# A change to a kernel

A Trainium2 kernel in Tile for eight cores. Each change is traced through the code before it is run; then its result is given, and at the end why.

## The reference

~~~python
import math
import jax, jax.numpy as jnp
from jax import lax
import numpy as np
D_MODEL = 1024
BATCH = 1
SEQ = 1024
DEPTH = 1
N_ATTN_HEADS = 4
ATTN_HEAD_DIM = 64
ATTN_V_DIM = 2 * ATTN_HEAD_DIM
ATTN_QK_WIDTH = N_ATTN_HEADS * 2 * ATTN_HEAD_DIM
ATTN_WIDTH = N_ATTN_HEADS * ATTN_V_DIM
ROPE_THETA = 10000.0
Q_BLOCK = 128
CONV_WIDTH = 512
CONV_SIZE = 3
PEER_HEADS = 8
PEER_N_KEYS = 128
PEER_N_EXPERTS = PEER_N_KEYS * PEER_N_KEYS
PEER_HALF_DIM = 128
PEER_TOPK = 16
TOKEN_CHUNK = 128
NORM_EPS = 1e-6
IN_SIZES = (ATTN_QK_WIDTH, ATTN_QK_WIDTH, ATTN_WIDTH, CONV_WIDTH, CONV_WIDTH, CONV_WIDTH, D_MODEL, D_MODEL)
IN_WIDTH = 2 * ATTN_QK_WIDTH + ATTN_WIDTH + 3 * CONV_WIDTH + 2 * D_MODEL
kernel_name = "hybrid_diffattn_shortconv_peer_block"
def rmsnorm(x, w):
    xf = x.astype(jnp.float32)
    y = xf * lax.rsqrt(jnp.mean(xf * xf, axis=-1, keepdims=True) + NORM_EPS)
    return (y * w.astype(jnp.float32)).astype(x.dtype)
def rope_tables(seq, dim):
    inv_freq = 1.0 / (ROPE_THETA ** (jnp.arange(0, dim, 2, dtype=jnp.float32) / dim))
    ang = jnp.arange(seq, dtype=jnp.float32)[:, None] * inv_freq[None, :]
    ang = jnp.concatenate([ang, ang], axis=-1)
    return jnp.cos(ang), jnp.sin(ang)
def apply_rope(t, cos, sin):
    half = t.shape[-1] // 2
    t1, t2 = t[..., :half], t[..., half:]
    rot = jnp.concatenate([-t2, t1], axis=-1)
    c = cos[None, :, None, None, :].astype(t.dtype)
    s = sin[None, :, None, None, :].astype(t.dtype)
    return t * c + rot * s
def diff_attention(q, k, v, lam):
    b, s, h, _, dh = q.shape
    scale = 1.0 / math.sqrt(dh)
    nb = s // Q_BLOCK
    qb = jnp.moveaxis(q.reshape(b, nb, Q_BLOCK, h, 2, dh), 1, 0)
    def block(qblk):
        sc = jnp.einsum('bqhmd,bkhmd->bhmqk', qblk, k).astype(jnp.float32) * scale
        p = jax.nn.softmax(sc, axis=-1)
        diff = p[:, :, 0] - lam * p[:, :, 1]
        return jnp.einsum('bhqk,bkhe->bqhe', diff.astype(v.dtype), v)
    out = lax.map(block, qb)
    return jnp.moveaxis(out, 0, 1).reshape(b, s, h, v.shape[-1])
def short_conv(z, conv_w):
    c = z.shape[-1]
    return lax.conv_general_dilated(
        z, conv_w.reshape(CONV_SIZE, 1, c).astype(z.dtype), window_strides=(1,),
        padding=((CONV_SIZE // 2, CONV_SIZE // 2),),
        dimension_numbers=('NWC', 'WIO', 'NWC'), feature_group_count=c)
def mixer_block(xn, w_in, lq1, lk1, lq2, lk2, subln_w, conv_w, w_pa, w_pb, w_o, cos, sin, lambda_init):
    b, s, _ = xn.shape
    proj = xn @ w_in
    offs, acc = [], 0
    for sz in IN_SIZES[:-1]:
        acc += sz
        offs.append(acc)
    q, k, v, bg, cg, xc, ga, gb = jnp.split(proj, offs, axis=-1)
    q = apply_rope(q.reshape(b, s, N_ATTN_HEADS, 2, ATTN_HEAD_DIM), cos, sin)
    k = apply_rope(k.reshape(b, s, N_ATTN_HEADS, 2, ATTN_HEAD_DIM), cos, sin)
    v = v.reshape(b, s, N_ATTN_HEADS, ATTN_V_DIM)
    lam = (jnp.exp(jnp.sum(lq1.astype(jnp.float32) * lk1.astype(jnp.float32)))
           - jnp.exp(jnp.sum(lq2.astype(jnp.float32) * lk2.astype(jnp.float32))) + lambda_init)
    attn = diff_attention(q, k, v, lam)
    attn = rmsnorm(attn, subln_w) * (1.0 - lambda_init)
    y_attn = attn.reshape(b, s, ATTN_WIDTH) @ w_pa
    y_conv = (bg * short_conv(cg * xc, conv_w)) @ w_pb
    merged = jax.nn.sigmoid(ga) * y_attn + jax.nn.sigmoid(gb) * y_conv
    return merged @ w_o
def peer_ffn(hn, w_query, sub_keys, expert_u, expert_v):
    b, s, d = hn.shape
    chunks = hn.reshape(-1, TOKEN_CHUNK, d)
    def chunk(xc):
        c = xc.shape[0]
        q = (xc @ w_query).reshape(c, PEER_HEADS, 2, PEER_HALF_DIM)
        sc = jnp.einsum('chpd,hpnd->chpn', q, sub_keys).astype(jnp.float32)
        s1, i1 = lax.top_k(sc[:, :, 0], PEER_TOPK)
        s2, i2 = lax.top_k(sc[:, :, 1], PEER_TOPK)
        cand = (s1[..., :, None] + s2[..., None, :]).reshape(c, PEER_HEADS, PEER_TOPK * PEER_TOPK)
        cidx = (i1[..., :, None] * PEER_N_KEYS + i2[..., None, :]).reshape(c, PEER_HEADS, PEER_TOPK * PEER_TOPK)
        top, pos = lax.top_k(cand, PEER_TOPK)
        eidx = jnp.take_along_axis(cidx, pos, axis=-1)
        g = jax.nn.softmax(top, axis=-1)
        u = expert_u[eidx]
        a = jax.nn.gelu(jnp.einsum('chkd,cd->chk', u, xc), approximate=False)
        vv = expert_v[eidx]
        return jnp.einsum('chk,chkd->cd', (g.astype(a.dtype) * a), vv)
    out = lax.map(chunk, chunks)
    return out.reshape(b, s, d)
def setup_float32(seed: int = 0) -> dict:
    key = jax.random.key(0)
    ks = jax.random.split(key, 20)
    f32 = jnp.float32
    n = lambda k, shape, sc: jax.random.normal(k, shape, f32) * sc
    return {
        "x": n(ks[0], (BATCH, SEQ, D_MODEL), 1.0),
        "attn_norm_w": 1.0 + n(ks[1], (DEPTH, D_MODEL), 0.01),
        "w_in": n(ks[2], (DEPTH, D_MODEL, IN_WIDTH), D_MODEL ** -0.5),
        "lambda_q1": n(ks[3], (DEPTH, ATTN_HEAD_DIM), 0.1),
        "lambda_k1": n(ks[4], (DEPTH, ATTN_HEAD_DIM), 0.1),
        "lambda_q2": n(ks[5], (DEPTH, ATTN_HEAD_DIM), 0.1),
        "lambda_k2": n(ks[6], (DEPTH, ATTN_HEAD_DIM), 0.1),
        "subln_w": 1.0 + n(ks[7], (DEPTH, ATTN_V_DIM), 0.01),
        "conv_w": n(ks[8], (DEPTH, CONV_SIZE, CONV_WIDTH), CONV_SIZE ** -0.5),
        "w_proj_attn": n(ks[9], (DEPTH, ATTN_WIDTH, D_MODEL), ATTN_WIDTH ** -0.5),
        "w_proj_conv": n(ks[10], (DEPTH, CONV_WIDTH, D_MODEL), CONV_WIDTH ** -0.5),
        "w_out": n(ks[11], (DEPTH, D_MODEL, D_MODEL), D_MODEL ** -0.5),
        "ffn_norm_w": 1.0 + n(ks[12], (DEPTH, D_MODEL), 0.01),
        "w_query": n(ks[13], (DEPTH, D_MODEL, PEER_HEADS * 2 * PEER_HALF_DIM), D_MODEL ** -0.5),
        "sub_keys": n(ks[14], (DEPTH, PEER_HEADS, 2, PEER_N_KEYS, PEER_HALF_DIM), PEER_HALF_DIM ** -0.5),
        "expert_u": n(ks[15], (DEPTH, PEER_N_EXPERTS, D_MODEL), D_MODEL ** -0.5),
        "expert_v": n(ks[16], (DEPTH, PEER_N_EXPERTS, D_MODEL), PEER_HEADS ** -0.5),
        "final_norm_w": 1.0 + n(ks[17], (D_MODEL,), 0.01),
    }
def reference_float32(x, attn_norm_w, w_in, lambda_q1, lambda_k1, lambda_q2, lambda_k2, subln_w, conv_w,
              w_proj_attn, w_proj_conv, w_out, ffn_norm_w, w_query, sub_keys, expert_u, expert_v,
              final_norm_w):
    cos, sin = rope_tables(x.shape[1], ATTN_HEAD_DIM)
    h = x
    for l in range(DEPTH):
        lambda_init = 0.8 - 0.6 * math.exp(-0.3 * l)
        xn = rmsnorm(h, attn_norm_w[l])
        h = h + mixer_block(xn, w_in[l], lambda_q1[l], lambda_k1[l], lambda_q2[l], lambda_k2[l],
                            subln_w[l], conv_w[l], w_proj_attn[l], w_proj_conv[l], w_out[l],
                            cos, sin, lambda_init)
        hn = rmsnorm(h, ffn_norm_w[l])
        h = h + peer_ffn(hn, w_query[l], sub_keys[l], expert_u[l], expert_v[l])
    return rmsnorm(h, final_norm_w)
_drawn_inputs = setup_float32
def setup_float32(seed=0):
    import zlib
    import numpy as np
    out = dict(_drawn_inputs(seed))
    spreads = {}
    factors = {'attn_norm_w': 2.833,
     'lambda_q1': 12.741,
     'lambda_q2': 64.0,
     'subln_w': 40.488,
     'ffn_norm_w': 28.192,
     'final_norm_w': 33.034,
     'lambda_k1': 3.14}
    for name, (base, spread) in spreads.items():
        noise = np.random.default_rng([zlib.crc32(name.encode()), seed]).standard_normal(out[name].shape)
        drawn = base * np.exp(spread * noise) if base else spread * noise
        out[name] = __import__('jax').numpy.asarray(drawn.astype(out[name].dtype))
    for name, factor in factors.items():
        out[name] = (out[name] * factor).astype(out[name].dtype)
    return out
def setup_inputs():
    return {k: jnp.asarray(v).astype(jnp.bfloat16) for k, v in setup_float32(0).items()}
def reference(**inputs):
    out = reference_float32(**{k: v.astype(jnp.float32) for k, v in inputs.items()})
    return jax.tree.map(lambda v: v.astype(jnp.bfloat16), out)
~~~

## The kernel

This version passes the check below.

~~~python
import numpy as np
import concourse.bass as bass
from concourse import mybir
BF = mybir.dt.bfloat16
F16 = mybir.dt.float16
F32 = mybir.dt.float32
FR = mybir.dt.float32r
U32 = mybir.dt.uint32
ALU = mybir.AluOpType
ACTF = mybir.ActivationFunctionType
AX = mybir.AxisListType
GRP = [list(range(8))]
CORES = ("core_a", "core_b", "hbm")
def input_shard_spec():
    return {"expert_u": (None, CORES, None), "expert_v": (None, CORES, None)}
def _tables():
    inv = 1.0 / (10000.0 ** (np.arange(0, 64, 2, dtype=np.float32) / np.float32(64)))
    ang = np.arange(1024, dtype=np.float32)[:, None] * inv[None, :].astype(np.float32)
    ang = np.concatenate([ang, ang], axis=-1).astype(np.float32)
    c, s = np.cos(ang).T, np.sin(ang).T
    c2 = np.concatenate([c * 0.125, c], 0).astype(np.float32)
    s2 = np.concatenate([s * 0.125, s], 0).astype(np.float32)
    sign = np.where((np.arange(128) % 64) < 32, -1.0, 1.0).astype(np.float32)
    s2 = s2 * sign[:, None]
    perm = np.zeros((128, 128), np.float32)
    for p in range(128):
        perm[p ^ 32, p] = 1.0
    ident = np.eye(128, dtype=np.float32)
    iota16 = np.repeat(np.arange(128, dtype=np.float32)[:, None], 16, 1).reshape(-1)
    iotar = np.repeat(np.arange(16, dtype=np.float32), 128)
    sel = np.zeros((128, 240), np.float32)
    for p in range(128):
        sel[p, 112 + p % 16] = 1.0
    return c2, s2, perm, ident, iota16, iotar, sel
def kernel(tc, ins, outs):
    nc = tc.nc
    c2, s2, perm_np, ident_np, iota16_np, iotar_np, sel_np = _tables()
    out = outs[0]
    d_c = nc.inline_tensor(c2.astype(np.float16), name="tabc")
    d_s = nc.inline_tensor(s2.astype(np.float16), name="tabs")
    d_perm = nc.inline_tensor(perm_np, name="tabperm")
    d_id = nc.inline_tensor(ident_np, name="tabid")
    d_small = nc.inline_tensor(np.broadcast_to(np.concatenate([iota16_np, iotar_np])[None], (128, 4096)).copy(), name="tabiota")
    d_sel = nc.inline_tensor(sel_np, name="tabsel")
    pid = nc.sync.partition_id()
    pida = nc.scalar.partition_id()
    persist = tc.alloc_tile_pool(name="persist", bufs=1, side="left")
    uT = persist.tile([128, 8, 2048], BF, name="uT")
    keysT = persist.tile([128, 16, 128], BF, name="keysT")
    hnTs = persist.tile([128, 8, 128], F16, name="hnTs")
    h_sb = persist.tile([128, 1024], F32, name="h_sb")
    x_own = persist.tile([128, 1024], BF, name="x_own")
    idf = persist.tile([128, 128], F32, name="idf")
    idh = persist.tile([128, 128], F16, name="idh")
    sel = persist.tile([128, 240], BF, name="sel")
    fwr = persist.tile([128, 1024], BF, name="fwr")
    fnr = persist.tile([128, 1024], BF, name="fnr")
    eps = persist.tile([128, 1], F32, name="eps")
    small = persist.tile([128, 64], F32, name="small")
    lamt = persist.tile([128, 4, 64], BF, name="lamt")
    subw = persist.tile([128, 1], BF, name="subw")
    nc.vector.memset(eps[:], 1e-6)
    mhalf = persist.tile([128, 1], F32, name="mhalf")
    nc.vector.memset(mhalf[:], -0.5)
    post = tc.alloc_tile_pool(name="post", bufs=1, side="left")
    wts = tc.alloc_tile_pool(name="wts", bufs=1, side="left")
    wpa = wts.tile([128, 4, 1024], BF, name="wpa")
    wpb = wts.tile([128, 4, 1024], BF, name="wpb")
    wout = wts.tile([128, 8, 1024], BF, name="wout")
    inp = tc.alloc_tile_pool(name="inp", bufs=1, side="left")
    attn = tc.alloc_tile_pool(name="attn", bufs=1, side="right")
    ps = tc.alloc_tile_pool(name="ps1", bufs=1, space=bass.MemoryType.PSUM)
    def pst(nm, tag, shape=(128, 512), dt=F32):
        return ps.tile(list(shape), dt, name=nm, tag=tag, bufs={"s": 3, "pj": 2, "st": 2, "mr": 1}[tag])
    def HS(hf):
        return slice(hf * 512, (hf + 1) * 512)
    xT = inp.tile([128, 8, 1024], BF, name="xT")
    w16 = inp.tile([128, 8, 768], F16, name="w16")
    wb = w16[:].bitcast(BF)
    anw = inp.tile([128, 8], BF, name="anw")
    ropec = inp.tile([128, 1024], F16, name="ropec")
    ropes = inp.tile([128, 1024], F16, name="ropes")
    permr = inp.tile([128, 128], FR, name="permr")
    ones = inp.tile([128, 128], BF, name="ones")
    cwb = attn.tile([128, 3], BF, name="cwb")
    x0 = ins["x"][0]
    wv = ins["w_in"][0].rearrange("(k p) c -> p k c", p=128)
    def wload(eng, off, base, n, idx):
        eng.dma_start(out=wb[:, :, off:off + n], in_=wv[:, :, bass.ds(base + idx * n, n)])
    with tc.manual_schedule(engines={mybir.EngineType.SP, mybir.EngineType.Activation}):
        with nc.allow_non_contiguous_dma(reason="small"):
            nc.scalar.dma_start(out=anw[:], in_=ins["attn_norm_w"][0].rearrange("(k p) -> p k", p=128))
        wload(nc.scalar, 0, 0, 64, pida)
        wload(nc.scalar, 64, 512, 64, pida)
        nc.scalar.dma_start(out=permr[:].bitcast(F32), in_=d_perm[:, :])
        for k in range(8):
            nc.sync.dma_start_transpose(out=xT[:, k, :], in_=x0[:, k * 128:(k + 1) * 128])
        wload(nc.sync, 128, 1024, 128, pid // 2)
        nc.sync.dma_start(out=ropec[:], in_=d_c[:, :])
        nc.sync.dma_start(out=ropes[:], in_=d_s[:, :])
        nc.sync.dma_start(out=idf[:], in_=d_id[:, :])
        wload(nc.sync, 256, 1536, 64, pid)
        wload(nc.sync, 320, 2048, 64, pid)
        wload(nc.sync, 448, 2560, 64, pid)
        with nc.allow_non_contiguous_dma(reason="small"):
            nc.sync.dma_start(out=cwb[64:128, :], in_=ins["conv_w"][0].rearrange("j c -> c j")[bass.ds(pid * 64, 64), :])
        wload(nc.sync, 512, 3072, 128, pid)
        wload(nc.sync, 640, 4096, 128, pid)
        for k in range(8):
            nc.sync.dma_start_transpose(out=uT[:, k, :], in_=ins["expert_u"][0][:, k * 128:(k + 1) * 128])
        nc.sync.dma_start_transpose(out=keysT[:].rearrange("p a b -> p (a b)"),
                                    in_=ins["sub_keys"][0].rearrange("h q n d -> (h q n) d"))
        for i, nm in enumerate(["lambda_q1", "lambda_k1", "lambda_q2", "lambda_k2"]):
            nc.sync.dma_start(out=lamt[:, i, :], in_=ins[nm][0:1, :].to_broadcast([128, 64]))
        with nc.allow_non_contiguous_dma(reason="small"):
            nc.sync.dma_start(out=subw[:], in_=ins["subln_w"][0].rearrange("(p o) -> p o", o=1))
        nc.sync.dma_start(out=wpa[:], in_=ins["w_proj_attn"][0].rearrange("(k p) n -> p k n", p=128))
        for R in range(8):
            nc.sync.dma_start(out=wpb[16 * R:16 * R + 16], in_=ins["w_proj_conv"][0][64 * R:64 * R + 64, :].rearrange("(c i) n -> i c n", i=16))
        nc.sync.dma_start(out=x_own[:], in_=x0[bass.ds(pid * 128, 128), :])
        nc.sync.dma_start(out=wout[:], in_=ins["w_out"][0].rearrange("(k p) n -> p k n", p=128))
        nc.sync.dma_start(out=fwr[:], in_=ins["ffn_norm_w"][0:1, :].to_broadcast([128, 1024]))
        nc.sync.dma_start(out=fnr[:], in_=ins["final_norm_w"].rearrange("(o n) -> o n", o=1).to_broadcast([128, 1024]))
    nc.vector.memset(ones[:], 1.0 / 1024)
    nc.gpsimd.memset(w16[:, :, 384:448], 0.0)
    def wscale(eng, a, b):
        eng.tensor_tensor(out=w16[:, :, a:b], in0=wb[:, :, a:b], in1=anw[:].unsqueeze(2).to_broadcast([128, 8, b - a]), op=ALU.mult)
    PT = attn.tile([128, 8, 1024], F16, name="PT")
    PTb = PT[:].bitcast(BF)
    ssp = [pst("ssp", "pj") for _ in range(2)]
    qkp = [pst("qkp", "s") for _ in range(2)]
    wscale(nc.vector, 0, 128)
    for k in range(8):
        xsq = PTb[:, k, :]
        if k in (1, 3, 5):
            nc.scalar.activation(xsq, xT[:, k, :], ACTF.Square)
        else:
            nc.vector.tensor_tensor(out=xsq, in0=xT[:, k, :], in1=xT[:, k, :], op=ALU.mult)
        for hf in range(2):
            nc.tensor.matmul(ssp[hf][:], lhsT=ones[:], rhs=PTb[:, k, HS(hf)], start=(k == 0), stop=(k == 7))
        for hf in range(2):
            nc.tensor.matmul(qkp[hf][:], lhsT=w16[:, k, 0:128], rhs=xT[:, k, HS(hf)], start=(k == 0), stop=(k == 7))
    Rb = attn.tile([128, 1024], F32, name="Rb")
    def t1(nm, dt=F32):
        return attn.tile([128, 1024], dt, name=nm, tag="t1", bufs=4)
    sse = t1("sse")
    tq = t1("tq", FR)
    uq = t1("uq")
    wq_ = t1("wq_")
    qT = attn.tile([128, 1024], FR, name="qT")
    kT = attn.tile([128, 1024], FR, name="kT")
    Rm = attn.tile([128, 1024], F32, name="Rm")
    o128 = attn.tile([128, 1], F32, name="o128")
    rc = attn.tile([128, 8], F32, name="rc")
    vaug = attn.tile([128, 8, 130], F16, name="vaug")
    nc.gpsimd.memset(kT[64:65, :].bitcast(F32), -1.0)
    nc.gpsimd.memset(vaug[:, :, 128:130], 1.0)
    nc.gpsimd.memset(o128[:], 1.0 / 128)
    with tc.manual_schedule(engines={mybir.EngineType.PE, mybir.EngineType.DVE, mybir.EngineType.Pool}):
        wscale(nc.vector, 128, 256)
        for hf in range(2):
            nc.scalar.activation(sse[:, HS(hf)], ssp[hf][:], ACTF.Ln, bias=eps[:], scale=1.0)
        for hf in range(2):
            nc.scalar.activation(Rb[:, HS(hf)], sse[:, HS(hf)], ACTF.Exp, scale=-0.5)
        vps = [pst("vp", "s"), pst("vp", "mr")]
        for hf in range(2):
            for i in range(4):
                for k in range(8):
                    nc.tensor.matmul(vps[hf][:, i * 128:(i + 1) * 128], lhsT=xT[:, k, hf * 512 + i * 128:hf * 512 + (i + 1) * 128], rhs=w16[:, k, 128:256],
                                     start=(k == 0), stop=(k == 7))
        wscale(nc.vector, 256, 384)
        nc.vector.tensor_copy(idh[:], idf[:])
        rots = []
        for hf in range(2):
            nc.vector.tensor_tensor(out=tq[:, HS(hf)], in0=qkp[hf][:], in1=Rb[:, HS(hf)], op=ALU.mult)
            rot = pst("rot", "st")
            nc.tensor.matmul(rot[:], lhsT=permr[:], rhs=tq[:, HS(hf)], start=True, stop=True)
            nc.gpsimd.tensor_tensor(out=uq[:, HS(hf)], in0=tq[:, HS(hf)].bitcast(F32), in1=ropec[:, HS(hf)], op=ALU.mult)
            rots.append(rot)
        rcp = pst("rcp", "s")
        for i in range(8):
            nc.tensor.matmul(rcp[:, i:i + 1], lhsT=Rb[:, i * 128:(i + 1) * 128], rhs=o128[:], start=True, stop=True)
        nc.scalar.copy(rc[:], rcp[:, 0:8])
        for hf in range(2):
            nc.vector.tensor_tensor(out=wq_[:, HS(hf)], in0=rots[hf][:], in1=ropes[:, HS(hf)], op=ALU.mult)
            nc.vector.tensor_tensor(out=kT[0:64, HS(hf)], in0=uq[64:128, HS(hf)], in1=wq_[64:128, HS(hf)], op=ALU.add)
            nc.vector.tensor_tensor(out=qT[0:64, HS(hf)], in0=uq[0:64, HS(hf)], in1=wq_[0:64, HS(hf)], op=ALU.add)
        wscale(nc.gpsimd, 448, 512)
        nc.gpsimd.tensor_copy(Rm[0:64, :], Rb[0:64, :])
        nc.gpsimd.tensor_tensor(out=Rm[64:128, :], in0=Rb[64:128, :], in1=Rb[64:128, :], op=ALU.mult)
        wscale(nc.gpsimd, 512, 640)
        wscale(nc.gpsimd, 640, 768)
    for hf in range(2):
        for i in range(4):
            nc.scalar.activation(vaug[:, hf * 4 + i, 0:128], vps[hf][:, i * 128:(i + 1) * 128], ACTF.Copy, scale=rc[:, hf * 4 + i:hf * 4 + i + 1])
    mz = attn.tile([128, 8, 65], BF, name="mz")
    nc.gpsimd.memset(mz[:], 0.0)
    m2 = attn.tile([128, 8, 2], F32, name="m2")
    o_sb = attn.tile([128, 8, 128], F16, name="o_sb")
    def rowmax(hf):
        bs = slice(4 * hf, 4 * hf + 4)
        for i in range(4 * hf, 4 * hf + 4):
            for kh in range(2):
                sp = pst("sp", "s")
                nc.tensor.matmul(sp[:], lhsT=qT[0:64, i * 128:(i + 1) * 128], rhs=kT[0:64, HS(kh)], start=True, stop=True)
                nc.vector.reduce_max(m2[:, i, kh:kh + 1], sp[:], axis=AX.X)
        nc.vector.tensor_tensor(out=mz[:, bs, 64:65], in0=m2[:, bs, 0:1], in1=m2[:, bs, 1:2], op=ALU.max)
        mrow = pst("mrow", "mr")
        for i in range(4 * hf, 4 * hf + 4):
            nc.tensor.matmul(mrow[0:65, (i % 4) * 128:(i % 4 + 1) * 128], lhsT=mz[:, i, :], rhs=idh[:], start=True, stop=True)
        nc.scalar.copy(qT[64:65, HS(hf)], mrow[64:65, :])
    def expst(hf):
        for j in range(8):
            stp = pst("stp", "st")
            nc.tensor.matmul(stp[:], lhsT=kT[0:65, j * 128:(j + 1) * 128], rhs=qT[0:65, HS(hf)], start=True, stop=True)
            nc.scalar.activation(PT[:, j, HS(hf)], stp[:], ACTF.Exp)
    def pv(hf):
        for i in range(4 * hf, 4 * hf + 4):
            op_ = pst("op_", "s")
            for j in range(8):
                nc.tensor.matmul(op_[:, 0:129], lhsT=PT[:, j, i * 128:(i + 1) * 128], rhs=vaug[:, j, 0:129], start=(j == 0), stop=(j == 7))
            ri = attn.tile([128, 1], F32, name="ri", bufs=2)
            nc.vector.reciprocal(ri[:], op_[:, 128:129])
            nc.vector.tensor_scalar(out=o_sb[:, i, :], in0=op_[:, 0:128], scalar1=ri[:], scalar2=None, op0=ALU.mult)
    def proj(a, b, hf):
        p = pst("pj", "pj")
        for k in range(8):
            nc.tensor.matmul(p[:], lhsT=w16[:, k, a:b], rhs=xT[:, k, HS(hf)], start=(k == 0), stop=(k == 7))
        return p
    O = post.tile([128, 8, 128], F16, name="O")
    cvr = post.tile([128, 4, 128], F16, name="cvr")
    thr = post.tile([128, 2, 8, 128], F16, name="thr")
    bps = [proj(256, 384, hf) for hf in range(2)]
    rowmax(0)
    bc = t1("bc")
    z = attn.tile([128, 1028], FR, name="z")
    nc.gpsimd.memset(z[:, 0:1].bitcast(F32), 0.0)
    nc.gpsimd.memset(z[:, 1025:1028].bitcast(F32), 0.0)
    nc.gpsimd.memset(z[0:64, 1:1025].bitcast(F32), 0.0)
    dg = attn.tile([128, 3, 128], FR, name="dg")
    nc.gpsimd.memset(dg[:].bitcast(F32), 0.0)
    cwf = attn.tile([128, 3], F32, name="cwf")
    nc.gpsimd.tensor_copy(cwf[64:128, :], cwb[64:128, :])
    for j in range(3):
        nc.gpsimd.tensor_scalar(out=dg[64:128, j, 0:64], in0=idf[64:128, 64:128], scalar1=cwf[64:128, j:j + 1], scalar2=None, op0=ALU.mult)
    for hf in range(2):
        nc.vector.tensor_tensor(out=bc[:, HS(hf)], in0=bps[hf][:], in1=Rm[:, HS(hf)], op=ALU.mult)
        p = proj(384, 512, hf)
        nc.vector.tensor_tensor(out=z[64:128, 1 + hf * 512:513 + hf * 512], in0=p[64:128, :], in1=bc[64:128, HS(hf)], op=ALU.mult)
    rowmax(1)
    expst(0)
    pv(0)
    expst(1)
    pv(1)
    with tc.collective(replica_groups=GRP, shared_outs=[O[:]], sems=1, stream="o") as cc:
        n0 = cc.remote_dma_broadcast_einops(O[:], o_sb[:], remote_sem=cc.sems[0], rearrange="R p S e -> S p R e")
        cc.wait_inc(cc.sems[0], n0, acquire=[O[:]])
    lp = post.tile([128, 2, 64], F32, name="lp")
    nc.gpsimd.tensor_tensor(out=lp[:], in0=lamt[:, 0::2, :], in1=lamt[:, 1::2, :], op=ALU.mult)
    nc.vector.reduce_sum(small[:, 0:2], lp[:], axis=AX.X)
    nc.scalar.activation(small[:, 2:4], small[:, 0:2], ACTF.Exp)
    nc.vector.tensor_tensor(out=small[:, 4:5], in0=small[:, 3:4], in1=small[:, 2:3], op=ALU.subtract)
    nc.vector.tensor_scalar(out=small[:, 5:6], in0=small[:, 4:5], scalar1=-0.2, scalar2=None, op0=ALU.add)
    subs = post.tile([128, 1], F32, name="subs")
    nc.vector.tensor_scalar(out=subs[:], in0=subw[:], scalar1=0.8, scalar2=None, op0=ALU.mult)
    th = attn.tile([128, 2, 1024], F16, name="th")
    cv = attn.tile([64, 1024], F16, name="cv")
    tg = [t1("tg") for g in range(2)]
    def gate(g, hf):
        p = proj(512 + 128 * g, 640 + 128 * g, hf)
        nc.vector.tensor_tensor(out=tg[g][:, HS(hf)], in0=p[:], in1=Rb[:, HS(hf)], op=ALU.mult)
        nc.scalar.activation(th[:, g, HS(hf)], tg[g][:, HS(hf)], ACTF.Tanh, scale=0.5)
    def gsend_th(g):
        with tc.collective(replica_groups=GRP, shared_outs=[thr[:, g]], sems=1, stream="g") as cc:
            n0 = cc.remote_dma_broadcast_einops(thr[:, g], th[:, g, :].rearrange("p (s t) -> p s t", s=8), remote_sem=cc.sems[0], rearrange="R p S t -> S p R t")
            cc.wait_inc(cc.sems[0], n0, acquire=[thr[:, g]])
    with tc.manual_schedule(engines={mybir.EngineType.PE, mybir.EngineType.DVE, mybir.EngineType.Activation}):
        gate(1, 0)
        gate(1, 1)
        gsend_th(1)
        for hf in range(2):
            cvp = pst("cvp", "pj")
            for j in range(3):
                nc.tensor.matmul(cvp[:], lhsT=dg[:, j, :], rhs=z[:, hf * 512 + j:hf * 512 + j + 512], start=(j == 0), stop=(j == 2))
            nc.vector.scalar_tensor_tensor(out=cv[:, HS(hf)], in0=cvp[0:64, :], scalar=1.0 / 16, in1=bc[0:64, HS(hf)], op0=ALU.mult, op1=ALU.mult)
        with tc.collective(replica_groups=GRP, shared_outs=[cvr[:]], sems=1, stream="g") as cc:
            n0 = cc.remote_dma_broadcast_einops(cvr[:], cv[:].rearrange("p (s t) -> p s t", s=8), remote_sem=cc.sems[0], rearrange="R (c i) S t -> S (R i) c t", sizes={"c": 4})
            cc.wait_inc(cc.sems[0], n0, acquire=[cvr[:]])
        gate(0, 0)
        dif = post.tile([128, 4, 128], F32, name="dif")
        nc.vector.scalar_tensor_tensor(out=dif[:], in0=O[:, 1::2, :], scalar=small[:, 5:6], in1=O[:, 0::2, :], op0=ALU.mult, op1=ALU.add)
        dsq = post.tile([128, 4, 128], F32, name="dsq", tag="mh", bufs=2)
        nc.vector.scalar_tensor_tensor(out=dsq[:], in0=dif[:], scalar=1.0 / 128, in1=dif[:], op0=ALU.mult, op1=ALU.mult)
        nc.vector.reduce_sum(small[:, 8:12], dsq[:], axis=AX.X)
        nc.vector.tensor_scalar(out=small[:, 12:16], in0=small[:, 8:12], scalar1=1e-6, scalar2=None, op0=ALU.add)
        gate(0, 1)
        nc.gpsimd.tensor_tensor(out=small[:, 16:20], in0=small[:, 12:16], in1=mhalf[:].to_broadcast([128, 4]), op=ALU.pow)
        gsend_th(0)
        at16 = post.tile([128, 4, 128], F16, name="at16")
        nc.vector.tensor_tensor(out=at16[:], in0=dif[:], in1=small[:, 16:20].unsqueeze(2).to_broadcast([128, 4, 128]), op=ALU.mult)
        atp = pst("atp", "st", (128, 4, 128), F16)
        for k in range(4):
            nc.tensor.transpose(atp[:, k, :], at16[:, k, :], idh[:])
        atT = post.tile([128, 4, 128], F16, name="atT")
        nc.vector.tensor_scalar(out=atT[:], in0=atp[:], scalar1=subs[:], scalar2=None, op0=ALU.mult)
        yb = post.tile([128, 1024], F32, name="yb")
        yaps = []
        for hf in range(2):
            yap = pst("yap", "s")
            for r in range(4):
                for k in range(4):
                    nc.tensor.matmul(yap[:, r * 128:(r + 1) * 128], lhsT=wpa[:, k, hf * 512 + r * 128:hf * 512 + (r + 1) * 128], rhs=atT[:, k, :], start=(k == 0), stop=(k == 3))
            yaps.append(yap)
        for hf in range(2):
            ycp = pst("ycp", "pj")
            for r in range(4):
                for k in range(4):
                    nc.tensor.matmul(ycp[:, r * 128:(r + 1) * 128], lhsT=wpb[:, k, hf * 512 + r * 128:hf * 512 + (r + 1) * 128], rhs=cvr[:, k, :], start=(k == 0), stop=(k == 3))
            nc.vector.scalar_tensor_tensor(out=yb[:, HS(hf)], in0=thr[:, 1].rearrange("p r t -> p (r t)")[:, HS(hf)], scalar=1.0, in1=ycp[:], op0=ALU.add, op1=ALU.mult)
        mg = post.tile([128, 8, 128], F16, name="mg")
        for hf in range(2):
            sl = HS(hf)
            mgt = post.tile([128, 512], F32, name="mgt", tag="mh", bufs=2)
            nc.vector.scalar_tensor_tensor(out=mgt[:], in0=thr[:, 0].rearrange("p r t -> p (r t)")[:, sl], scalar=1.0, in1=yaps[hf][:], op0=ALU.add, op1=ALU.mult)
            nc.vector.scalar_tensor_tensor(out=mg[:, hf * 4:hf * 4 + 4, :].rearrange("p r t -> p (r t)"), in0=mgt[:], scalar=1.0 / 16, in1=yb[:, sl], op0=ALU.mult, op1=ALU.add)
        junk = post.tile([128, 512], BF, name="junk")
        hps = [pst("hp", "st"), pst("hp", "st")]
        for rh in range(2):
            for hf in range(2):
                for r in range(4 * rh, 4 * rh + 4):
                    nc.tensor.matmul(hps[hf][:], lhsT=mg[:, r, :], rhs=wout[:, r, HS(hf)], start=(r == 0), stop=(r == 7))
        for hf in range(2):
            nc.vector.scalar_tensor_tensor(out=h_sb[:, HS(hf)], in0=hps[hf][:], scalar=8.0, in1=x_own[:, HS(hf)], op0=ALU.mult, op1=ALU.add)
            nc.scalar.activation(junk[:], h_sb[:, HS(hf)], ACTF.Square, scale=1.0 / 32, accum_out=small[:, 20 + hf:21 + hf])
        nc.vector.tensor_scalar(out=small[:, 23:24], in0=small[:, 20:21], scalar1=small[:, 21:22], scalar2=1e-6, op0=ALU.add, op1=ALU.add)
        nc.gpsimd.tensor_tensor(out=small[:, 22:23], in0=small[:, 23:24], in1=mhalf[:], op=ALU.pow)
        hn16 = post.tile([128, 1024], F16, name="hn16")
        for hf in range(2):
            nc.vector.scalar_tensor_tensor(out=hn16[:, HS(hf)], in0=h_sb[:, HS(hf)], scalar=small[:, 22:23], in1=fwr[:, HS(hf)], op0=ALU.mult, op1=ALU.mult)
            hnp = pst("hnp", "s", (128, 4, 128), F16)
            for k in range(4):
                nc.tensor.transpose(hnp[:, k, :], hn16[:, (hf * 4 + k) * 128:(hf * 4 + k + 1) * 128], idh[:])
            nc.scalar.copy(hnTs[:, hf * 4:hf * 4 + 4, :], hnp[:])
    inp.release()
    wts.release()
    post.release()
    attn.release()
    ps.release()
    wvp = tc.alloc_tile_pool(name="wvp", bufs=1, side="right", reuse_waits="tile")
    wqs = wvp.tile([128, 8, 2048], BF, name="wqs", tag="wv")
    hnT = wvp.tile([128, 8, 8, 128], F16, name="hnT", tag="hnT")
    with tc.collective(replica_groups=GRP, shared_outs=[hnT[:]], sems=1) as cc:
        n0 = cc.remote_dma_broadcast_einops(hnT[:], hnTs[:], remote_sem=cc.sems[0], repeat="R p k t -> S p R k t")
        cc.wait_inc(cc.sems[0], n0, acquire=[hnT[:]])
    for q4 in range(4):
        nc.sync.dma_start(out=wqs[:, :, q4 * 512:(q4 + 1) * 512], in_=ins["w_query"][0].rearrange("(k p) n -> p k n", p=128)[:, :, q4 * 512:(q4 + 1) * 512])
    ffn = tc.alloc_tile_pool(name="ffn", bufs=1, side="left", reuse_waits="tile")
    iota16 = ffn.tile([128, 128, 16], BF, name="iota16")
    iotar = ffn.tile([128, 16, 16, 8], BF, name="iotar")
    nc.gpsimd.dma_start(out=iota16[:].rearrange("p a b -> p (a b)"), in_=d_small[:, 0:2048])
    nc.gpsimd.dma_start(out=iotar[:].rearrange("p a b c -> p (a b c)"), in_=d_small[:, 2048:4096])
    nc.gpsimd.dma_start(out=sel[:], in_=d_sel[:, :])
    A = ffn.tile([128, 16, 1024], BF, name="A")
    psU = tc.alloc_tile_pool(name="psU", bufs=1, space=bass.MemoryType.PSUM, reuse_waits="tile")
    psS = tc.alloc_tile_pool(name="psS", bufs=1, space=bass.MemoryType.PSUM, reuse_waits="tile")
    gat = tc.alloc_tile_pool(name="gat", bufs=1, side="left", reuse_waits="tile")
    qTp = gat.tile([128, 16, 128], F16, name="qTp")
    sps = psS.tile([128, 16, 128], F32, name="sps")
    for q4 in range(4):
        qp = psU.tile([128, 512], F32, name="qp", tag="o%d" % (q4 % 2), bufs=2)
        for m in range(4):
            hpi = q4 * 4 + m
            for k in range(8):
                nc.tensor.matmul(qp[:, m * 128:(m + 1) * 128], lhsT=wqs[:, k, hpi * 128:(hpi + 1) * 128], rhs=hnTs[:, k, :], start=(k == 0), stop=(k == 7))
        nc.scalar.copy(qTp[:, q4 * 4:q4 * 4 + 4, :].rearrange("p a b -> p (a b)"), qp[:, 0:512])
        for m in range(4):
            hpi = q4 * 4 + m
            nc.tensor.matmul(sps[:, hpi, :], lhsT=qTp[:, hpi, :], rhs=keysT[:, hpi, :], start=True, stop=True)
    V = wvp.tile([128, 16, 1024], BF, name="V", tag="wv")
    for a4 in range(4):
        nc.sync.dma_start(out=V[:, a4 * 4:a4 * 4 + 4, :], in_=ins["expert_v"][0].rearrange("(a p) n -> p a n", p=128)[:, a4 * 4:a4 * 4 + 4, :])
    s1 = gat.tile([128, 16, 128], F32, name="s1")
    vv = gat.tile([128, 16, 16], F32, name="vv")
    ix = gat.tile([128, 16, 16], U32, name="ix")
    for q4 in range(4):
        hs = range(q4 * 4, q4 * 4 + 4)
        for i in hs:
            nc.vector.max(out=vv[:, i, 0:8], in_=sps[:, i, :])
        for i in hs:
            nc.vector.match_replace(out=s1[:, i, :], in_to_replace=vv[:, i, 0:8], in_values=sps[:, i, :], imm_value=-3.0e38)
        for i in hs:
            nc.vector.max_index(out=ix[:, i, 0:8], in_max=vv[:, i, 0:8], in_values=sps[:, i, :])
        for i in hs:
            nc.vector.max(out=vv[:, i, 8:16], in_=s1[:, i, :])
        for i in hs:
            nc.vector.max_index(out=ix[:, i, 8:16], in_max=vv[:, i, 8:16], in_values=s1[:, i, :])
    cand = gat.tile([128, 8, 16, 16], F32, name="cand")
    nc.vector.tensor_tensor(out=cand[:], in0=vv[:, 0::2, :].unsqueeze(3).to_broadcast([128, 8, 16, 16]),
                            in1=vv[:, 1::2, :].unsqueeze(2).to_broadcast([128, 8, 16, 16]), op=ALU.add)
    candf = cand[:].rearrange("p h a b -> p h (a b)")
    cand2 = gat.tile([128, 8, 256], F32, name="cand2")
    top = gat.tile([128, 8, 16], F32, name="top")
    pos = gat.tile([128, 8, 16], U32, name="pos")
    for h4 in range(2):
        hs = range(h4 * 4, h4 * 4 + 4)
        for h in hs:
            nc.vector.max(out=top[:, h, 0:8], in_=candf[:, h, :])
        for h in hs:
            nc.vector.match_replace(out=cand2[:, h, :], in_to_replace=top[:, h, 0:8], in_values=candf[:, h, :], imm_value=-3.0e38)
        for h in hs:
            nc.vector.max_index(out=pos[:, h, 0:8], in_max=top[:, h, 0:8], in_values=candf[:, h, :])
        for h in hs:
            nc.vector.max(out=top[:, h, 8:16], in_=cand2[:, h, :])
        for h in hs:
            nc.vector.max_index(out=pos[:, h, 8:16], in_max=top[:, h, 8:16], in_values=cand2[:, h, :])
    ex = gat.tile([128, 8, 16], F32, name="ex")
    nc.vector.tensor_tensor(out=ex[:], in0=top[:], in1=top[:, :, 0:1].to_broadcast([128, 8, 16]), op=ALU.subtract)
    ex2 = gat.tile([128, 8, 16], F32, name="ex2")
    nc.scalar.activation(ex2[:], ex[:], ACTF.Exp)
    gs = gat.tile([128, 16], F32, name="gs")
    nc.vector.reduce_sum(gs[:, 0:8], ex2[:], axis=AX.X)
    nc.vector.reciprocal(gs[:, 8:16], gs[:, 0:8])
    ent = gat.tile([128, 3, 16, 8], F32, name="ent")
    nc.vector.tensor_tensor(out=ent[:, 2].rearrange("p k h -> p h k"), in0=ex2[:], in1=gs[:, 8:16].unsqueeze(2).to_broadcast([128, 8, 16]), op=ALU.mult)
    rr = gat.tile([128, 2, 8, 16], U32, name="rr")
    nc.vector.tensor_scalar(out=rr[:, 0], in0=pos[:], scalar1=4, scalar2=None, op0=ALU.logical_shift_right)
    nc.vector.tensor_scalar(out=rr[:, 1], in0=pos[:], scalar1=15, scalar2=None, op0=ALU.bitwise_and)
    rf = gat.tile([128, 2, 16, 8], BF, name="rf")
    ixf = gat.tile([128, 2, 16, 8], BF, name="ixf")
    for w in range(2):
        nc.vector.tensor_copy(rf[:, w].rearrange("p k h -> p h k"), rr[:, w])
        nc.vector.tensor_copy(ixf[:, w].rearrange("p r h -> p h r"), ix[:, w::2, :])
    for w in range(2):
        eq = gat.tile([128, 16, 128], BF, name="eq", bufs=2)
        nc.vector.tensor_tensor(out=eq[:], in0=rf[:, w].rearrange("p k h -> p (k h)").unsqueeze(1).to_broadcast([128, 16, 128]),
                                in1=iotar[:].rearrange("p r k h -> p r (k h)"), op=ALU.is_equal)
        nc.vector.tensor_tensor(out=eq[:].rearrange("p r (k h) -> p r k h", h=8), in0=eq[:].rearrange("p r (k h) -> p r k h", h=8),
                                in1=ixf[:, w].unsqueeze(2).to_broadcast([128, 16, 16, 8]), op=ALU.mult)
        for n in (8, 4, 2):
            nc.vector.tensor_tensor(out=eq[:, 0:n, :], in0=eq[:, 0:n, :], in1=eq[:, n:2 * n, :], op=ALU.add)
        nc.vector.tensor_tensor(out=ent[:, w].rearrange("p k h -> p (k h)"), in0=eq[:, 0, :], in1=eq[:, 1, :], op=ALU.add)
    entT = ffn.tile([128, 3, 128], BF, name="entT")
    psS.release()
    psG = tc.alloc_tile_pool(name="psG", bufs=1, space=bass.MemoryType.PSUM, reuse_waits="tile")
    ep = psG.tile([128, 512], F32, name="ep", tag="g", bufs=4)
    for w in range(3):
        nc.tensor.transpose(ep[:, w * 128:(w + 1) * 128], ent[:, w].rearrange("p k h -> p (k h)"), idf[:])
    nc.vector.tensor_copy(entT[:].rearrange("p a b -> p (a b)"), ep[:, 0:384])
    gat.release()
    gp_ = tc.alloc_tile_pool(name="gp", bufs=1, side="left", reuse_waits="tile")
    Grs = []
    oas, obs, Gss = {}, {}, {}
    def onehot(j):
        ts = slice(16 * j, 16 * j + 16)
        oa = gp_.tile([128, 128, 16], BF, name="oa", bufs=2)
        ob = gp_.tile([128, 128, 16], BF, name="ob", bufs=2)
        for w, o in ((0, oa), (1, ob)):
            nc.vector.tensor_tensor(out=o[:], in0=iota16[:], in1=entT[:, w, ts].unsqueeze(1).to_broadcast([128, 128, 16]), op=ALU.is_equal)
        nc.vector.tensor_tensor(out=oa[:], in0=oa[:], in1=entT[:, 2, ts].unsqueeze(1).to_broadcast([128, 128, 16]), op=ALU.mult)
        oas[j], obs[j] = oa, ob
    def gmm(j, b):
        if b == 0:
            Gss[j] = gp_.tile([128, 8, 16, 16], BF, name="Gs", bufs=2)
        gpp = psG.tile([128, 4, 128], F32, name="gpp", tag="g", bufs=4)
        for t in range(4):
            nc.tensor.matmul(gpp[:, t, :], lhsT=obs[j][:, :, 4 * b + t], rhs=oas[j][:, :, 4 * b + t], start=True, stop=True)
        nc.scalar.copy(Gss[j][:, :, :, 4 * b:4 * b + 4], gpp[:].rearrange("p t (s a) -> p s a t", s=8))
    def gsend(j):
        Gs = Gss[j]
        Gr = gp_.tile([128, 8, 16, 16], BF, name="Gr", bufs=5)
        with tc.collective(replica_groups=GRP, shared_outs=[Gr[:]], sems=1, stream="g") as cc:
            n0 = cc.remote_dma_broadcast_einops(Gr[:].rearrange("p r a t -> p r (a t)"), Gs[:].rearrange("p s a t -> p s (a t)"),
                                                remote_sem=cc.sems[0], rearrange="R p S f -> S p R f")
            cc.wait_inc(cc.sems[0], n0, acquire=[Gr[:]])
        Grs.append(Gr)
    def ublock(a):
        ups = [psU.tile([128, 512], F32, name="up", tag="o%d" % hf, bufs=2) for hf in range(2)]
        for hf in range(2):
            for k in range(8):
                nc.tensor.matmul(ups[hf][:], lhsT=uT[:, k, a * 128:(a + 1) * 128], rhs=hnT[:, hf * 4:hf * 4 + 4, k, :],
                                 start=(k == 0), stop=(k == 7))
            nc.scalar.activation(A[:, a, hf * 512:(hf + 1) * 512], ups[hf][:], ACTF.Gelu)
    Av = A[:].rearrange("p a (r t) -> p a r t", r=8)
    Ws = {}
    ops = {}
    def wmul(j):
        W = gp_.tile([128, 16, 8, 16], BF, name="W", bufs=2)
        for hf in range(4):
            asl = slice(hf * 4, hf * 4 + 4)
            nc.vector.tensor_tensor(out=W[:, asl], in0=Av[:, asl, :, 16 * j:16 * j + 16], in1=Grs[j][:].rearrange("p r a t -> p a r t")[:, asl], op=ALU.mult)
        Ws[j] = W
    def vmm(j, alo, ahi, hfs=(0, 1)):
        if j not in ops:
            ops[j] = [psU.tile([128, 512], F32, name="op2", tag="o%d" % hf, bufs=2) for hf in range(2)]
        for a in range(alo, ahi):
            for hf in hfs:
                nc.tensor.matmul(ops[j][hf][:], lhsT=Ws[j][:, a].rearrange("p r t -> p (r t)"), rhs=V[:, a, hf * 512:(hf + 1) * 512],
                                 start=(a == 0), stop=(a == 15))
    y_sb = gp_.tile([128, 1024], BF, name="y_sb")
    def reduce_(j, pt, c0, c1):
        ysl = y_sb[16 * j:16 * j + 16, c0:c1]
        with tc.collective(replica_groups=GRP, shared_outs=[ysl], shared_ins=[pt[:]], sems=1, stream="p") as cc:
            n0 = cc.remote_dma_broadcast_einops(ysl, pt[:], remote_sem=cc.sems[0], reduce="R (S i) n -> S i n", op=ALU.add)
            cc.wait_inc(cc.sems[0], n0, acquire=[ysl], acquire_for_writing=[pt[:]])
    def evac(j):
        pt = gp_.tile([128, 1024], BF, name="pt", bufs=2)
        nc.scalar.copy(pt[:, 0:512], ops[j][0][:])
        nc.vector.tensor_copy(pt[:, 512:1024], ops[j][1][:])
        reduce_(j, pt, 0, 1024)
    def evac_half(j, hf):
        pt = gp_.tile([128, 512], BF, name="pth", bufs=2)
        nc.scalar.copy(pt[:, 0:256], ops[j][hf][:, 0:256])
        nc.vector.tensor_copy(pt[:, 256:512], ops[j][hf][:, 256:512])
        reduce_(j, pt, 512 * hf, 512 * hf + 512)
    fa = wvp.tile([128, 8, 1024], BF, name="fa", tag="hnT")
    h2 = gp_.tile([128, 1024], F32, name="h2")
    jk = gp_.tile([128, 1024], BF, name="jk")
    fo = gp_.tile([128, 1024], BF, name="fo")
    outv = out[0].rearrange("(r p) n -> p r n", p=128)
    def final(lo, hi, send, halves=1):
        q = slice(lo, hi)
        w = 1024 // halves
        for c in range(halves):
            cs = slice(c * w, c * w + w)
            nc.vector.tensor_tensor(out=h2[q, cs], in0=y_sb[q, cs], in1=h_sb[q, cs], op=ALU.add)
            nc.scalar.activation(jk[q, cs], h2[q, cs], ACTF.Square, scale=1.0 / 32, accum_out=small[q, 28 + c:29 + c])
        if halves == 2:
            nc.vector.tensor_scalar(out=small[q, 31:32], in0=small[q, 28:29], scalar1=small[q, 29:30], scalar2=1e-6, op0=ALU.add, op1=ALU.add)
        else:
            nc.vector.tensor_scalar(out=small[q, 31:32], in0=small[q, 28:29], scalar1=1e-6, scalar2=None, op0=ALU.add)
        nc.gpsimd.tensor_tensor(out=small[q, 32:33], in0=small[q, 31:32], in1=mhalf[q], op=ALU.pow)
        nc.vector.scalar_tensor_tensor(out=fo[q], in0=h2[q], scalar=small[q, 32:33], in1=fnr[q], op0=ALU.mult, op1=ALU.mult)
        p = slice(send, hi)
        with tc.collective(replica_groups=GRP, shared_outs=[fa[p]], sems=1, stream="f") as cc:
            n0 = cc.remote_dma_broadcast_einops(fa[p], fo[p], remote_sem=cc.sems[0], repeat="R p n -> S p R n")
            cc.wait_inc(cc.sems[0], n0, acquire=[fa[p]])
        nc.sync.dma_start(out=outv[p], in_=fa[p])
    for a in range(16):
        ublock(a)
        if a in (9, 11, 13):
            onehot((a - 9) // 2)
            for b in range(4):
                gmm((a - 9) // 2, b)
            gsend((a - 9) // 2)
    onehot(3)
    for b in range(4):
        gmm(3, b)
    gsend(3)
    onehot(4)
    with tc.manual_schedule(engines={mybir.EngineType.PE, mybir.EngineType.DVE, mybir.EngineType.Activation}):
        wmul(0)
        for j in range(8):
            if j >= 1:
                evac(j - 1)
            if j + 1 < 8:
                wmul(j + 1)
            if j < 7:
                for b in range(4):
                    vmm(j, 4 * b, 4 * b + 4)
                    if j + 4 < 8:
                        gmm(j + 4, b)
            else:
                vmm(j, 0, 16, (0,))
                vmm(j, 0, 16, (1,))
            if j + 4 < 8:
                gsend(j + 4)
            if j + 5 < 8:
                onehot(j + 5)
            if j in (3, 5, 7):
                i = (j - 3) // 2
                final(32 * i, 32 * i + 32, 32 * i)
        evac_half(7, 0)
        final(96, 112, 96)
        evac_half(7, 1)
        final(96, 128, 112, 2)
    gp_.release()
    ffn.release()
    persist.release()
    wvp.release()
    psG.release()
    psU.release()
~~~

## The check

Each version is built for the chip and then run in the instruction-level simulator with its race detector on. The run must end, and the outputs must be finite and agree with the reference within bounds. A version can fail by a data race, a semaphore race, a deadlock, NaN or inf, wrong values, a read of memory that it has not written, or a refusal by the build. The simulator fills memory that was never written with NaN and refuses most reads of bytes that still belong to an earlier tile. Tile gives a tile its slot at its first write; tiles of one tag take their slots in the order in which the code first writes them, while other ready work may be reordered; a deadlock over slots is found when the kernel is built.

## Change 1, to the kernel above

~~~diff
--- before.py
+++ after.py
@@ -129,17 +129,31 @@
     PTb = PT[:].bitcast(BF)
     ssp = [pst("ssp", "pj") for _ in range(2)]
     qkp = [pst("qkp", "s") for _ in range(2)]
-    wscale(nc.vector, 0, 128)
+    warm = pst("warm", "mr")
+    wrm = attn.tile([128, 512], BF, name="wrm")
+    nc.vector.memset(wrm[:], 0.0)
+    for i in range(14):
+        nc.tensor.matmul(warm[:], lhsT=ones[:], rhs=wrm[:], start=True, stop=True)
+    def sq(k):
+        if k in (1, 3, 5):
+            nc.scalar.activation(PTb[:, k, :], xT[:, k, :], ACTF.Square)
+        else:
+            nc.vector.tensor_tensor(out=PTb[:, k, :], in0=xT[:, k, :], in1=xT[:, k, :], op=ALU.mult)
+    def ssmm(k, first, last):
+        for hf in range(2):
+            nc.tensor.matmul(ssp[hf][:], lhsT=ones[:], rhs=PTb[:, k, HS(hf)], start=first, stop=last)
+    def qkmm(k):
+        for hf in range(2):
+            nc.tensor.matmul(qkp[hf][:], lhsT=w16[:, k, 0:128], rhs=xT[:, k, HS(hf)], start=(k == 0), stop=(k == 7))
     for k in range(8):
-        xsq = PTb[:, k, :]
+        sq(k)
+        if k == 2:
+            wscale(nc.vector, 0, 128)
         if k in (1, 3, 5):
-            nc.scalar.activation(xsq, xT[:, k, :], ACTF.Square)
-        else:
-            nc.vector.tensor_tensor(out=xsq, in0=xT[:, k, :], in1=xT[:, k, :], op=ALU.mult)
-        for hf in range(2):
-            nc.tensor.matmul(ssp[hf][:], lhsT=ones[:], rhs=PTb[:, k, HS(hf)], start=(k == 0), stop=(k == 7))
-        for hf in range(2):
-            nc.tensor.matmul(qkp[hf][:], lhsT=w16[:, k, 0:128], rhs=xT[:, k, HS(hf)], start=(k == 0), stop=(k == 7))
+            nc.vector.tensor_tensor(out=PTb[:, k, :], in0=PTb[:, k - 1, :], in1=PTb[:, k, :], op=ALU.add)
+        if k in (1, 3, 5, 6, 7):
+            ssmm(k, k == 1, k == 7)
+        qkmm(k)
     Rb = attn.tile([128, 1024], F32, name="Rb")
     def t1(nm, dt=F32):
         return attn.tile([128, 1024], dt, name=nm, tag="t1", bufs=4)
@@ -162,12 +176,15 @@
             nc.scalar.activation(sse[:, HS(hf)], ssp[hf][:], ACTF.Ln, bias=eps[:], scale=1.0)
         for hf in range(2):
             nc.scalar.activation(Rb[:, HS(hf)], sse[:, HS(hf)], ACTF.Exp, scale=-0.5)
+        nc.scalar.activation(Rm[0:64, :], sse[0:64, :], ACTF.Exp, scale=-0.5)
+        nc.scalar.activation(Rm[64:128, :], sse[64:128, :], ACTF.Exp, scale=-1.0)
         vps = [pst("vp", "s"), pst("vp", "mr")]
         for hf in range(2):
             for i in range(4):
                 for k in range(8):
                     nc.tensor.matmul(vps[hf][:, i * 128:(i + 1) * 128], lhsT=xT[:, k, hf * 512 + i * 128:hf * 512 + (i + 1) * 128], rhs=w16[:, k, 128:256],
                                      start=(k == 0), stop=(k == 7))
+        wscale(nc.gpsimd, 448, 512)
         wscale(nc.vector, 256, 384)
         nc.vector.tensor_copy(idh[:], idf[:])
         rots = []
@@ -185,9 +202,6 @@
             nc.vector.tensor_tensor(out=wq_[:, HS(hf)], in0=rots[hf][:], in1=ropes[:, HS(hf)], op=ALU.mult)
             nc.vector.tensor_tensor(out=kT[0:64, HS(hf)], in0=uq[64:128, HS(hf)], in1=wq_[64:128, HS(hf)], op=ALU.add)
             nc.vector.tensor_tensor(out=qT[0:64, HS(hf)], in0=uq[0:64, HS(hf)], in1=wq_[0:64, HS(hf)], op=ALU.add)
-        wscale(nc.gpsimd, 448, 512)
-        nc.gpsimd.tensor_copy(Rm[0:64, :], Rb[0:64, :])
-        nc.gpsimd.tensor_tensor(out=Rm[64:128, :], in0=Rb[64:128, :], in1=Rb[64:128, :], op=ALU.mult)
         wscale(nc.gpsimd, 512, 640)
         wscale(nc.gpsimd, 640, 768)
     for hf in range(2):
@@ -231,8 +245,10 @@
     cvr = post.tile([128, 4, 128], F16, name="cvr")
     thr = post.tile([128, 2, 8, 128], F16, name="thr")
     bps = [proj(256, 384, hf) for hf in range(2)]
+    bc = t1("bc")
+    for hf in range(2):
+        nc.vector.tensor_tensor(out=bc[:, HS(hf)], in0=bps[hf][:], in1=Rm[:, HS(hf)], op=ALU.mult)
     rowmax(0)
-    bc = t1("bc")
     z = attn.tile([128, 1028], FR, name="z")
     nc.gpsimd.memset(z[:, 0:1].bitcast(F32), 0.0)
     nc.gpsimd.memset(z[:, 1025:1028].bitcast(F32), 0.0)
@@ -244,7 +260,6 @@
     for j in range(3):
         nc.gpsimd.tensor_scalar(out=dg[64:128, j, 0:64], in0=idf[64:128, 64:128], scalar1=cwf[64:128, j:j + 1], scalar2=None, op0=ALU.mult)
     for hf in range(2):
-        nc.vector.tensor_tensor(out=bc[:, HS(hf)], in0=bps[hf][:], in1=Rm[:, HS(hf)], op=ALU.mult)
         p = proj(384, 512, hf)
         nc.vector.tensor_tensor(out=z[64:128, 1 + hf * 512:513 + hf * 512], in0=p[64:128, :], in1=bc[64:128, HS(hf)], op=ALU.mult)
     rowmax(1)
@@ -295,7 +310,16 @@
         nc.vector.tensor_scalar(out=small[:, 12:16], in0=small[:, 8:12], scalar1=1e-6, scalar2=None, op0=ALU.add)
         gate(0, 1)
         nc.gpsimd.tensor_tensor(out=small[:, 16:20], in0=small[:, 12:16], in1=mhalf[:].to_broadcast([128, 4]), op=ALU.pow)
+        ycps = []
+        for hf in range(2):
+            ycp = pst("ycp", "s")
+            for r in range(4):
+                for k in range(4):
+                    nc.tensor.matmul(ycp[:, r * 128:(r + 1) * 128], lhsT=wpb[:, k, hf * 512 + r * 128:hf * 512 + (r + 1) * 128], rhs=cvr[:, k, :], start=(k == 0), stop=(k == 3))
+            ycps.append(ycp)
         gsend_th(0)
+        yb = post.tile([128, 1024], F32, name="yb")
+        yaps = []
         at16 = post.tile([128, 4, 128], F16, name="at16")
         nc.vector.tensor_tensor(out=at16[:], in0=dif[:], in1=small[:, 16:20].unsqueeze(2).to_broadcast([128, 4, 128]), op=ALU.mult)
         atp = pst("atp", "st", (128, 4, 128), F16)
@@ -303,20 +327,14 @@
             nc.tensor.transpose(atp[:, k, :], at16[:, k, :], idh[:])
         atT = post.tile([128, 4, 128], F16, name="atT")
         nc.vector.tensor_scalar(out=atT[:], in0=atp[:], scalar1=subs[:], scalar2=None, op0=ALU.mult)
-        yb = post.tile([128, 1024], F32, name="yb")
-        yaps = []
-        for hf in range(2):
-            yap = pst("yap", "s")
+        for hf in range(2):
+            nc.vector.scalar_tensor_tensor(out=yb[:, HS(hf)], in0=thr[:, 1].rearrange("p r t -> p (r t)")[:, HS(hf)], scalar=1.0, in1=ycps[hf][:], op0=ALU.add, op1=ALU.mult)
+        for hf in range(2):
+            yap = pst("yap", "pj")
             for r in range(4):
                 for k in range(4):
                     nc.tensor.matmul(yap[:, r * 128:(r + 1) * 128], lhsT=wpa[:, k, hf * 512 + r * 128:hf * 512 + (r + 1) * 128], rhs=atT[:, k, :], start=(k == 0), stop=(k == 3))
             yaps.append(yap)
-        for hf in range(2):
-            ycp = pst("ycp", "pj")
-            for r in range(4):
-                for k in range(4):
-                    nc.tensor.matmul(ycp[:, r * 128:(r + 1) * 128], lhsT=wpb[:, k, hf * 512 + r * 128:hf * 512 + (r + 1) * 128], rhs=cvr[:, k, :], start=(k == 0), stop=(k == 3))
-            nc.vector.scalar_tensor_tensor(out=yb[:, HS(hf)], in0=thr[:, 1].rearrange("p r t -> p (r t)")[:, HS(hf)], scalar=1.0, in1=ycp[:], op0=ALU.add, op1=ALU.mult)
         mg = post.tile([128, 8, 128], F16, name="mg")
         for hf in range(2):
             sl = HS(hf)
@@ -509,8 +527,7 @@
         reduce_(j, pt, 0, 1024)
     def evac_half(j, hf):
         pt = gp_.tile([128, 512], BF, name="pth", bufs=2)
-        nc.scalar.copy(pt[:, 0:256], ops[j][hf][:, 0:256])
-        nc.vector.tensor_copy(pt[:, 256:512], ops[j][hf][:, 256:512])
+        nc.scalar.copy(pt[:], ops[j][hf][:])
         reduce_(j, pt, 512 * hf, 512 * hf + 512)
     fa = wvp.tile([128, 8, 1024], BF, name="fa", tag="hnT")
     h2 = gp_.tile([128, 1024], F32, name="h2")
@@ -570,8 +587,8 @@
                 i = (j - 3) // 2
                 final(32 * i, 32 * i + 32, 32 * i)
         evac_half(7, 0)
+        evac_half(7, 1)
         final(96, 112, 96)
-        evac_half(7, 1)
         final(96, 128, 112, 2)
     gp_.release()
     ffn.release()
~~~

### Trace

1. Hunks in order.
 - Startup: new PSUM tile `warm` (tag "mr"), new SBUF tile `wrm`, 14 matmuls. Squares are summed in pairs in `PTb`, and `wscale(nc.vector, 0, 128)` moves inside the k loop.
 - `Rm`: two ACT `Exp` instructions from `sse` replace two Pool instructions. `wscale(nc.gpsimd, 448, 512)` moves up.
 - `bc`: both halves are computed before `rowmax(0)`.
 - Mixer tail: `ycp` goes to tag "s" and earlier; `yap` goes to tag "pj".
 - `evac_half`: one ACT copy per half. `evac_half(7, 1)` moves above `final(96, 112, 96)`.

2. `warm`: does it disturb tag "mr", which has one slot? Its first write precedes that of the second `vp` tile, and nothing reads it. Once the 14 matmuls finish, the slot goes to `vps[1]`. `ones` is filled by the earlier `nc.vector.memset(ones[:], 1.0 / 1024)` and `wrm` by its own memset. The operands are bf16 with 512 fp32 columns out, one bank.

3. Space for `wrm` (1024 bytes). Per partition, padded to 32 bytes:
 - persist: 32768+4096+2048+4096+2048+512+256+480+2048+2048+32+256+512+32+32 = 51264.
 - post: 2048+1024+4096+512+32+2048+4096+1024+1024+4096+2048+1024+2048 = 25120.
 - wts: 32768.
 - inp: 16384+12288+32+2048+2048+512+256 = 33568.
 - attn with `wrm`: 66400+1024 = 67424.
 The total is 210144. The Trainium skill's SBUF page gives about 208 KiB usable, so about 2,700 bytes remain and it fits.

4. Sum of squares by hand.
 - k=0: square to row 0, no `ssmm`.
 - k=1: ACT square to row 1, row 0 added, `ssmm(1, True, False)`.
 - k=3 covers rows 2 and 3; k=5 covers rows 4 and 5.
 - k=6 alone, then k=7 with stop.
 All eight rows enter once, and the group opens at its first matmul. The in-place add has identical input and output patterns, and bf16 rounding of a pair is small.

5. Q/K projection: is `w16[:, k, 0:128]` scaled before each `qkmm(k)`? The scale is in place: it writes `out=w16[:, :, a:b]` from `in0=wb[:, :, a:b]`, where `wb = w16[:].bitcast(BF)`. Before it, those bytes hold the bf16 patterns loaded by `wload(nc.scalar, 0, 0, 64, pida)` and `wload(nc.scalar, 64, 512, 64, pida)`. The trips now run:
 - k=0: `sq(0)`; no scale; `qkmm(0)` reads `w16[:, 0, 0:128]`.
 - k=1: `sq(1)`, add, `ssmm`, `qkmm(1)` reads `w16[:, 1, 0:128]`.
 - k=2: `sq(2)`, then `wscale(nc.vector, 0, 128)`, then `qkmm(2)`.
 - k=7: reads scaled bytes.
 Dependencies follow the order of the code, so the matmuls of k=0 and k=1 depend on the DMA writes, and the scale becomes a later write that waits for those reads. No reordering can put it first.

6. What do those two trips multiply by? Raw bf16 bits are read as fp16. A weight near 2^-5 has bf16 pattern 0x3D00, which as fp16 is 1.25; 2^-4 is 0x3D80, or 1.375. Signs survive, but magnitudes become about 1.2 where the scaled weight should be about 0.03 × 2.8 ≈ 0.09. With 256 of 1024 channels so weighted, q and k elements have spread about 16 × 1.2 ≈ 19 instead of about 2.8.

7. Does this stay finite? Scores have spread near 19 × 19 × 8 / 8 ≈ 370, with row maxima perhaps 1000 to 2300. The maximum is subtracted after rounding to bf16 in `mz`, an error of at most about 4 up to 2048 and 8 up to 4096. Exp of 8 is about 3000, which fits fp16 `PT`, and the row sum stays positive. So the softmax is finite, but far sharper and over other keys. No unwritten byte is read either, since the DMAs filled columns 0:128.

8. Can the output hide this? `o_sb` feeds `dif`, a normalisation and `subs` with subln_w scaled by about 40, so attention is a large part of `h_sb`. The expert choice follows from it too. Both the residual and the selected experts change on all eight cores.

9. `Rm`: `Exp` with scale -0.5 on partitions 0:64 is Rb, and with -1.0 on 64:128 it is Rb squared. This matches the removed Pool lines. `sse` is the first of four "t1" tiles; `bc`, the fifth, takes its slot only after these reads are done. `Rm` is written before `bc` reads it.

10. Moved `wscale(nc.gpsimd, 448, 512)`: its columns come from one DMA and are read later by `proj(384, 512, hf)`. Columns 384:448 are still zeroed by the Pool memset. Both remain ordered.

11. `bc` before `rowmax(0)`: this frees the two "pj" slots sooner, and `z` still reads `bc` afterwards.

12. Mixer tail slots: the two `ycp` tiles take "s" slots after the `op_` tiles, whose readers are on DVE earlier. `yap` takes "pj" after the two `gate(0, ·)` tiles, whose DVE reads precede it. The second `hnp` later needs an "s" slot freed by a `yb` read, which comes before `hn16` on DVE. No cycle appears in the PE and DVE orders. `cvr` is acquired before `ycp` reads it.

13. Tail: `nc.scalar.copy(pt[:], ops[j][hf][:])` is a legal PSUM read into SBUF. "pth" has two slots for two calls. `final(96, 112, 96)` reads `y_sb` rows 96 to 111, from j=6 and earlier, while `evac_half(7, 1)` targets rows 112 to 127.

14. Weighing: the one fault is step 5, and it holds on every schedule because the dependency tracker itself fixes the wrong order. It is properly ordered, so no race should be reported; slots and space close. The forecast is a run that ends with finite outputs that disagree with the reference, since `qkmm(0)` and `qkmm(1)` use unscaled bf16 bits as fp16 weights. Inf in `PT` is a lesser possibility, needing scores beyond about 4096.

Verdict before the run: it gives wrong values (chance of passing: 3 in 100).

### Result

The version gave wrong values.

~~~text
AssertionError: relative error 1.248995e+00 > 2e-2
assert 1.2489949753601421 < 0.02
~~~

## Trying a fix

Step 5 already found it: `wscale(nc.vector, 0, 128)` under `if k == 2:` follows `qkmm(0)` and `qkmm(1)`, so both read raw bf16 bits as fp16. The message's relative error 1.248995e+00 against the bound 2e-2 is that wrong q and k. Both calls must follow the scale.

~~~diff
--- before.py
+++ after.py
@@ -150,9 +150,12 @@
         if k == 2:
             wscale(nc.vector, 0, 128)
+            qkmm(0)
+            qkmm(1)
         if k in (1, 3, 5):
             nc.vector.tensor_tensor(out=PTb[:, k, :], in0=PTb[:, k - 1, :], in1=PTb[:, k, :], op=ALU.add)
         if k in (1, 3, 5, 6, 7):
             ssmm(k, k == 1, k == 7)
-        qkmm(k)
+        if k >= 2:
+            qkmm(k)
     Rb = attn.tile([128, 1024], F32, name="Rb")
     def t1(nm, dt=F32):
~~~

The scale keeps its place after three squares, and all eight `qkmm` calls now come after it, in order 0 to 7, so each group still opens at k=0 and closes at k=7. No tile or byte is added. The failing run reached the comparison, so build and slots closed. What remains is a value error that the large one hid, such as the bf16 rounding of paired squares, or a race on a shifted schedule; both look small. Chance of passing: 88 in 100.

The patched version passed the check.

The run confirms that deferring `qkmm(0)` and `qkmm(1)` until after the scale gives values within bounds; the patched version was not run on a chip. The patch cures the fault and keeps the scale after three squares. It gives up issuing the first two Q/K trips before the third square. Moving `wscale(nc.vector, 0, 128)` ahead of `qkmm(0)` would also mend it. The other hunks passed together, and none is proven alone.

## Why change 1 failed

The deciding rule comes from the code: `wb` is a bitcast of `w16`, so the scale converts in place, and dependencies follow the order in which the code writes the accesses. A read placed before the conversion is kept before it. Until the change, `wscale(nc.vector, 0, 128)` stood ahead of the loop and protected every trip. A chip would run the same ordered instructions on the same bits, so it would be harmed too.

The trace in hindsight. The forecast of the trace was right. Steps 5 and 6 decided it, and the bit patterns there recount correctly, as does step 3's total of 210144 bytes. Step 13 is false in "from j=6 and earlier": each `reduce_` writes rows 16j to 16j+15, so rows 96 to 111 come from j=6 alone; its conclusion stands. The magnitudes in step 7 are estimates; the message bears out finite and wrong. The patched version keeps the warm-up, paired squares, `Rm`, `bc`, tag swaps and tail order, and its pass settles those doubts together for the simulator. The trace named no second fault, and none showed.

To carry over. When an in-place conversion is moved later in the code, into a loop or otherwise, list every read of its bytes that now stands before it: dependency tracking keeps that order and hands the unconverted bits to those reads.
